# Hybrid block: RMS norm, gMLP branch, attention branch, gated merge, output projection

A Trainium2 kernel in raw Bass, and a series of changes to it. Each change is traced through the code, then its result is given.

The kernel runs four phases: normalise and project the input, the gMLP branch, the attention branch, and a gated merge with residual, final norm and output. Matrix operands are split into a rounded part (`hi`, mostly scalar engine; the vector engine for the `w_in` weights) and a remainder (`lo`, vector engine), and the tensor engine sums three products in PSUM. The `w_o_gmlp`, `w_o_sb` and `w_out` pieces of 256 columns pass through three carried buffers that later also hold `pa`, `x_sb` and `o_sb`. Each engine runs its own instruction stream, and counting semaphores such as `w_loaded`, `w_hi_done`, `w_lo_done` and `merged` order loads, rounding, subtraction and products. The last phase handles eight chunks of 256 positions, the first of which also prepares the `w_out` pieces.

## The inputs

The reference program's inputs, by name, type and shape:

~~~text
x: float32 [1, 2048, 1024]
norm_in: float32 [1, 1024]
w_in: float32 [1, 1024, 9216]
norm_v: float32 [1, 1024]
w_s: float32 [1, 8, 128, 128]
b_s: float32 [1, 8, 128]
w_o_gmlp: float32 [1, 1024, 1024]
w_o_sb: float32 [1, 1024, 1024]
w_out: float32 [1, 1024, 1024]
norm_final: float32 [1024]
~~~

## The kernel

This version passes the check below. Parts that the changes do not touch are left out, as marked.

~~~python
from contextlib import ExitStack
import concourse.bass as bass
from concourse import mybir
from concourse.alu_op_type import AluOpType as ALU
ACT = mybir.ActivationFunctionType
F32 = mybir.dt.float32
F32R = mybir.dt.float32r
P = 128
D = 1024
S = 2048
KT = D // P
NT = S // P
CW = 512
NC = S // CW
HEADS = 8
GROUPS = 8
EPS = 1e-6
SCALE = float(P) ** -0.5
MASKED = -1e30
WT = 2 * P
BANKS = 8
class Scope:
    def __init__(self, nc, memory, prefix):
        self.nc, self.memory, self.prefix, self.used = nc, memory, prefix, []
    def clear(self):
        self.nc.clear_and_free_semaphores(self.used)
        self.nc.all_engine_barrier()
    def sb(self, name, shape, dt=F32):
        return self.memory.enter_context(self.nc.sbuf_tensor(f"{self.prefix}_{name}", shape, dt))
    def ps(self, name, shape):
        return self.memory.enter_context(self.nc.psum_tensor(f"{self.prefix}_{name}", shape, F32))
    def sem(self, name):
        self.used.append(self.nc.alloc_semaphore(name=f"{self.prefix}_{name}"))
        return self.used[-1]
    def sems(self, name, n):
        return [self.sem(f"{name}{i}") for i in range(n)]
def wait_past(eng, sem, count):
    if not (isinstance(count, int) and count == 0):
        eng.wait_ge(sem, count)
def turns_from_first(eng, turns, body):
    body(0)
    with eng.Fori(1, turns) as t:
        body(t)
class Projection:
# ... lines 45 to 54 left out
    def start(self, reader):
        for i in range(BANKS):
            reader.sem_inc(self.free[i], 1)
    def load(self, sp, turn, b, pieces):
        wait_past(sp, self.w_ready[b], turn)
        for dst, src in pieces:
            sp.dma_start(dst, src).then_inc(self.w_loaded[b], 16)
    def by_rows(self, b, weights, at):
        return [(self.stage[:, b, h * KT // 2:(h + 1) * KT // 2, :],
                 weights[:, h * KT // 2:(h + 1) * KT // 2, bass.ds(at, WT)]) for h in range(2)]
# ... lines 65 to 89 left out
def norm_and_project(nc, x, norm_in, w_in, w_o_gmlp, s, carried):
    x_t = x.rearrange("a (t p) d -> (a t) p d", p=P)
    w_k = w_in.rearrange("a (k p) f -> p (a k) f", p=P)
    U, VA, ZA, Q, K, VB, ZB, GA, GB = (i * D for i in range(9))
# ... lines 94 to 96 left out
    UZ = KT // 2
    PER = D // WT // 2
    TURNS = UZ + PER * len(single)
    with ExitStack() as memory:
# ... lines 101 to 128 left out
        def _(sp):
            sp.dma_start(x_sb[:, 0], x_t[0]).then_inc(x_loaded[0], 16)
            sp.dma_start(x_sb[:, 1], x_t[1]).then_inc(x_loaded[1], 16)
            sp.dma_start(gain[:, :], norm_in[0:1, :].to_broadcast([P, D])).then_inc(gain_loaded, 16)
            for b in range(2):
                pj.load(sp, 0, b, [(pj.stage[:, b, :, 0:P], w_k[:, :, b * P:(b + 1) * P]),
# ... lines 135 to 172 left out
        def _(act):
            def sum_squares(t, b):
                act.wait_ge(x_loaded[b], 16 * t + 16)
                act.activation(o_sb[:, 2 * b:2 * b + 2].rearrange("p a c -> p (a c)"), x_sb[:, b], ACT.Square,
                               accum_out=sq_sum[:, b:b + 1]).then_inc(squared[b], 1)
# ... lines 178 to 212 left out
            for n, (_, func, dst) in enumerate(single):
                before = UZ + n * PER
                def one_output(t):
                    for b in range(2):
                        for i in range(BANKS):
                            m, c = divmod(i, NC)
                            row = ((2 * t + b) * 2 + m) * P
                            step = 2 * (t + before) + b
                            act.wait_ge(pj.full[b][i], t + (before + 1))
                            wait_past(act, stored[i], 16 * (step - (0 if i < NC else 2 * UZ)))
                            act.activation(o_sb[:, i], banks[i][:, :], func).then_inc(pj.free[i], 1)
# ... lines 224 to 234 left out
        def _(dve):
# ... lines 236 to 251 left out
            for b in range(2):
                dve.sem_inc(lo_done[b], 1)
            dve.wait_ge(gain_loaded, 16)
            mean(0, 0)
            scale(0, 0)
# ... lines 257 to 268 left out
            def split(t):
                for b in range(2):
                    pj.split(dve, t, b)
# ... lines 272 to 288 left out
N_CARRIED = 3
PW = 2 * P
PT = PW // P
NPW = S // PW
def w_piece(w, n):
    return w.rearrange("a (k p) f -> p (a k) f", p=P)[:, :, n * WT:(n + 1) * WT]
def round_weights(act, pieces, n, hi_done):
    stage, hi, _, loaded, count = pieces[n]
    act.wait_ge(loaded, count)
    act.activation(hi, stage, ACT.Copy).then_inc(hi_done, 1)
def rest_weights(dve, pieces, n, hi_done, lo_done):
    stage, hi, lo, _, _ = pieces[n]
    dve.wait_ge(hi_done, n + 1)
    dve.tensor_tensor(lo, stage, hi.bitcast(F32), ALU.subtract).then_inc(lo_done, 1)
def gate_and_project_a(nc, norm_v, w_s, b_s, w_o_gmlp, s, carried):
# ... lines 304 to 307 left out
    with ExitStack() as memory:
# ... lines 309 to 313 left out
        bias = sc.sb("bias", [P, GROUPS, P])
        gain = sc.sb("gain", [P, GROUPS])
        va = sc.sb("va", [P, 2, GROUPS, P])
        uz = sc.sb("uz", [P, 2, GROUPS, P])
# ... lines 318 to 330 left out
        p_ps = [sc.ps(f"p_ps{n}", [P, CW]) for n in range(4)]
        w_loaded, bias_loaded, gain_loaded, zeroed, ident_done, half_set, masked, w_turned, w_hi_done, w_done = (
            sc.sem(n) for n in ("w_loaded", "bias_loaded", "gain_loaded", "zeroed", "ident_done", "half_set",
                                "masked", "w_turned", "w_hi_done", "w_done"))
        wo_loaded = sc.sem("wo_loaded")
        wo_hi_done, wo_lo_done = sc.sem("wo_hi_done"), sc.sem("wo_lo_done")
        turned, squared, mean_done, rms_done, v_hi_done, v_lo_done, mixed, gained, biased, y_done, y_hi_done, \
            y_lo_done = (sc.sem(n) for n in (
# ... lines 339 to 349 left out
        N_WO = D // WT
        wo_pieces = [(carried.as_weights(n % 3), wo_hi[:, :, n * WT:(n + 1) * WT], wo_lo[:, :, n * WT:(n + 1) * WT],
                      *((wo_loaded, 16 * n) if n else (carried.wo_a_loaded, 16))) for n in range(N_WO)]
        @block.sync
        def _(sp):
            def load_tile(tile, b, at):
                first = isinstance(tile, int) and tile < 2
                if not first:
                    sp.wait_ge(turned, tile - 1)
# ... lines 359 to 362 left out
            def snap(x):
                return x if isinstance(x, int) else sp.snap(x)
            def load_wo(n):
                if n >= 2:
                    sp.wait_ge(wo_loaded, 16 * (n - 1))
                if n >= 3:
                    sp.wait_ge(wo_lo_done, n - 2)
                sp.dma_start(wo_pieces[n][0], w_piece(w_o_gmlp, n)).then_inc(wo_loaded, 16)
            sp.dma_start(va[:, 0], va_n[:, :, 0:P]).then_inc(va_loaded[0], 16)
            sp.dma_start(w_sb[:, :, :], w_s[0].rearrange("g t s -> t g s")).then_inc(w_loaded, 16)
            sp.dma_start(va[:, 1], va_n[:, :, P:2 * P]).then_inc(va_loaded[1], 16)
            with nc.allow_non_contiguous_dma(reason="1024 gains, one to a partition"):
                sp.dma_start(gain[:, :], norm_v[0].rearrange("(g c) -> c g", c=P)).then_inc(gain_loaded, 16)
            sp.dma_start(bias[:, :, :].rearrange("p g t -> p (g t)"),
                         b_s.rearrange("a g t -> a (g t)").to_broadcast([P, D])).then_inc(bias_loaded, 16)
            sp.dma_start(uz[:, 0], uz_n[:, :, 0:P]).then_inc(uz_loaded[0], 16)
            sp.dma_start(uz[:, 1], uz_n[:, :, P:2 * P]).then_inc(uz_loaded[1], 16)
            for n in range(1, N_WO):
                load_wo(n)
            def body(t, last):
                for b in range(2):
                    at = snap((2 * t + b) * PW)
                    ats = [snap((2 * t + b + 1) * PW + n * P) for n in range(PT)]
                    wait_past(sp, stored[b], 16 * t)
                    sp.dma_start(gate[:, b], ga_k[:, :, bass.ds(at, PW)]).then_inc(gate_loaded[b], 16)
                    if not (last and b == 1):
                        for n in range(PT):
                            load_tile(PT * (2 * t + b + 1) + n, n, ats[n])
            per_two_chunks(sp, body)
            sp.wait_ge(wo_lo_done, N_WO)
            for n, name in enumerate(("q_T", "k_T")):
                sp.dma_start(carried.buffer[n][:, :], s[name][0:P, :]).then_inc(carried.q_k_loaded, 16)
# ... lines 395 to 408 left out
            def add_bias(tile, b):
                pool.wait_ge(gained, tile + 1)
                pool.tensor_tensor(y[:, b], y[:, b], bias[:, :, :], ALU.add).then_inc(biased, 1)
# ... lines 412 to 420 left out
        def _(act):
            def sum_squares(tile, b):
                act.wait_ge(turned, tile + 1)
                act.activation(squares[:, :], v_ps[:, :], ACT.Square,
                               accum_out=sq_sum[:, b:b + 1]).then_inc(squared, 1)
            def round_v(tile, b):
                act.wait_ge(rms_done, tile + 1)
                if not isinstance(tile, int) or tile >= 2:
                    act.wait_ge(mixed, tile - 1)
                act.activation(v_hi[:, b], v_ps[:, :], ACT.Copy, scale=inv_rms[:, b:b + 1])\
                    .then_inc(v_hi_done, 1)
            def round_y(tile, b, chunk, cb):
                act.wait_ge(y_done, tile + 1)
                if not isinstance(chunk, int) or chunk >= 2:
                    act.wait_ge(full, KT * chunk - KT)
                act.activation(ya_hi[:, cb, :, b * P:(b + 1) * P], y[:, b], ACT.Copy).then_inc(y_hi_done, 1)
            act.wait_ge(w_turned, 1)
            act.activation(wT_hi[:, :, :].rearrange("p g t -> p (g t)"), m_ps[:, :], ACT.Copy).then_inc(w_hi_done, 1)
            sum_squares(0, 0)
            round_v(0, 0)
            round_weights(act, wo_pieces, 0, wo_hi_done)
            sum_squares(1, 1)
            round_v(1, 1)
            round_y(0, 0, 0, 0)
            round_weights(act, wo_pieces, 1, wo_hi_done)
            round_y(1, 1, 0, 0)
            for n in range(2, N_WO):
                round_weights(act, wo_pieces, n, wo_hi_done)
            def body(t, last):
                for b in range(2):
                    chunk = 2 * t + b
                    if not (last and b == 1):
                        nxt = PT * (chunk + 1)
                        sum_squares(nxt, 0)
                        round_v(nxt, 0)
                        sum_squares(nxt + 1, 1)
                        round_y(nxt, 0, chunk + 1, 1 - b)
                        round_v(nxt + 1, 1)
                        round_y(nxt + 1, 1, chunk + 1, 1 - b)
                    at = chunk * PW
                    act.wait_ge(gated, KT * chunk + KT)
                    act.dma_start(pa_k[:, :, bass.ds(at, PW)], gate[:, b]).then_inc(stored[b], 16)
            per_two_chunks(act, body)
            for b in range(2):
                act.wait_ge(stored[b], 16 * (NPW // 2))
        @block.vector
        def _(dve):
# ... lines 468 to 475 left out
            def gain_mix(tile, b):
                dve.wait_ge(mixed, tile + 1)
                dve.tensor_tensor(y[:, b], m_ps[:, :].rearrange("p (g t) -> p g t", g=GROUPS),
                                  gain[:, :].unsqueeze(2).to_broadcast([P, GROUPS, P]), ALU.mult)\
                    .then_inc(gained, 1)
            def times_uz(tile, b, loads):
                dve.wait_ge(biased, tile + 1)
                dve.wait_ge(uz_loaded[b], 16 * loads)
                dve.tensor_tensor(y[:, b], y[:, b], uz[:, b], ALU.mult).then_inc(y_done, 1)
            def rest_y(tile, b, cb):
                dve.wait_ge(y_hi_done, tile + 1)
                dve.tensor_tensor(ya_lo[:, cb, :, b * P:(b + 1) * P], y[:, b],
                                  ya_hi[:, cb, :, b * P:(b + 1) * P].bitcast(F32), ALU.subtract)\
                    .then_inc(y_lo_done, 1)
            dve.wait_ge(w_hi_done, 1)
            dve.tensor_tensor(wT_lo[:, :, :].rearrange("p g t -> p (g t)"), m_ps[:, :],
                              wT_hi[:, :, :].rearrange("p g t -> p (g t)").bitcast(F32), ALU.subtract)\
                .then_inc(w_done, 1)
            dve.wait_ge(gain_loaded, 16)
            mean(0, 0)
            rest_v(0, 0)
            rest_weights(dve, wo_pieces, 0, wo_hi_done, wo_lo_done)
            mean(1, 1)
            rest_v(1, 1)
            gain_mix(0, 0)
            times_uz(0, 0, 1)
            rest_y(0, 0, 0)
            gain_mix(1, 1)
            rest_weights(dve, wo_pieces, 1, wo_hi_done, wo_lo_done)
            times_uz(1, 1, 1)
            rest_y(1, 1, 0)
            for n in range(2, N_WO):
                rest_weights(dve, wo_pieces, n, wo_hi_done, wo_lo_done)
            def body(t, last):
                for b in range(2):
                    chunk = 2 * t + b
                    def apply_gate(k):
                        if k == 0:
                            dve.wait_ge(gate_loaded[b], 16 * t + 16)
                        dve.wait_ge(full, KT * chunk + (k + 1))
                        dve.tensor_tensor(gate[:, b, k], p_ps[k % 4][:, 0:PW], gate[:, b, k], ALU.mult)\
                            .then_inc(gated, 1)
                    if last and b == 1:
                        for k in range(KT):
                            apply_gate(k)
                        continue
                    nxt, cb = PT * (chunk + 1), 1 - b
                    mean(nxt, 0)
                    apply_gate(0)
                    rest_v(nxt, 0)
                    apply_gate(1)
                    gain_mix(nxt, 0)
                    apply_gate(2)
                    times_uz(nxt, 0, chunk + 2)
                    mean(nxt + 1, 1)
                    apply_gate(3)
                    rest_y(nxt, 0, cb)
                    rest_v(nxt + 1, 1)
                    apply_gate(4)
                    gain_mix(nxt + 1, 1)
                    apply_gate(5)
                    times_uz(nxt + 1, 1, chunk + 2)
                    apply_gate(6)
                    rest_y(nxt + 1, 1, cb)
                    apply_gate(7)
            per_two_chunks(dve, body)
        @block.tensor
        def _(pe):
# ... lines 544 to 568 left out
            def body(t, last):
                for b in range(2):
                    chunk = 2 * t + b
                    def project(k):
                        if k == 0:
                            pe.wait_ge(y_lo_done, PT * chunk + PT)
                        if isinstance(chunk, int) and chunk == 0 and k % 2 == 0:
                            pe.wait_ge(wo_lo_done, k // 2 + 1)
                        if not (isinstance(chunk, int) and chunk == 0 and k < 4):
                            pe.wait_ge(gated, KT * chunk + (k - 3))
                        out, ks = p_ps[k % 4][:, 0:PW], slice(k * P, (k + 1) * P)
                        for j in range(KT):
                            pe.matmul(out, wo_hi[:, j, ks], ya_hi[:, b, j], start=(j == 0), stop=False)
                            pe.matmul(out, wo_hi[:, j, ks], ya_lo[:, b, j], start=False, stop=False)
                            mm = pe.matmul(out, wo_lo[:, j, ks], ya_hi[:, b, j], start=False, stop=(j == KT - 1))
                        mm.then_inc(full, 1)
                    nxt = PT * (chunk + 1)
                    mixes = {} if last and b == 1 else {
                        0: lambda: turn(nxt, 0, chunk + 2), 2: lambda: mix(nxt, 0),
                        3: lambda: turn(nxt + 1, 1, chunk + 2), 5: lambda: mix(nxt + 1, 1)}
                    for k in range(KT):
                        if k in mixes:
                            mixes[k]()
                        project(k)
            per_two_chunks(pe, body)
QT = CW // P
NSUP = NT // QT
ZW = CW
Z_BANKS = 3
Y_BANKS = 2
AHEAD = 3
T_BANKS = 3
W_LAG = 0
QK_WEIGHT, QK_REST = 1, 3
SPLIT_PLACES = (4, 8, 12), (1, 2, 3, 5)
SPLITS = [("q", 0), ("q", 1), ("q", 2), ("k", 0), ("k", 1), ("q", 3), ("k", 2), ("k", 3)]
EARLY_SPLITS = 3
# ... lines 606 to 612 left out
def z_pieces(sup):
    return [("Z", i, at, min(ZW, (i + 1) * P - at)) for i in range(sup * QT, (sup + 1) * QT)
            for at in reversed(range(0, (i + 1) * P, ZW))]
# ... lines 616 to 629 left out
    def logits(*sups):
        return [(e, e[3] // P) for sup in sups for e in z_pieces(sup)]
    def splits(first, last):
        return [(("QK", part), QK_WEIGHT) for part in range(first, last)]
# ... lines 634 to 677 left out
def attention(nc, w_o_sb, s, carried):
    PIECES = sum(len(z_pieces(n)) for n in range(NSUP))
    PRODUCTS = sum(len(b_steps(n)) for n in range(NSUP))
    STEPS = NT // QT + PRODUCTS
    FIRST = sum(len(z_pieces(n)) for n in range(NSUP - 1))
    W_BUFS = 4
    RESTS = 4
    assert PRODUCTS % W_BUFS == 0
    with ExitStack() as memory:
# ... lines 687 to 717 left out
        def t_bank(t):
            return t_ps[t % T_BANKS]
        def last_user(n, a_head, buffers):
            return max(m for m in range(-a_head, n) if m % a_head % buffers == n % buffers)
        def copied(eng, h, t):
            if t >= 0 or not first_head(h):
                eng.wait_ge(lo_copied, STEPS * h + (t + 1))
        def product_of(e):
            return [k for k in kinds if k[0] == "B"].index(e)
        def buffer_free(eng, h, k):
            if not isinstance(h, int) or PRODUCTS * h + k >= W_BUFS:
                eng.wait_ge(product, PRODUCTS * h + (k - W_BUFS + 1))
        def steps_until(sup):
            return max(n + 1 for n, e in enumerate(kinds) if e[:2] == ("B", sup))
        V_READ = max(n + 1 for n, e in enumerate(kinds) if e[0] == "V")
        ALL = [e for n in range(NSUP) for e in z_pieces(n)]
        early = ALL[:FIRST]
        def pieces_before(i):
            return sum(e[1] < i for e in ALL)
        def quarter(part):
            which, n = SPLITS[part]
            return ((q_in, q_hi, q_lo) if which == "q" else (k_in, k_hi, k_lo)), slice(n * CW, (n + 1) * CW)
        def splits_for(sup):
            return max(SPLITS.index((which, n)) + 1 for which in "qk" for n in range(sup + 1))
        def first_head(h):
            return isinstance(h, int) and h == 0
        def products_until(sup):
            return sum(len(b_steps(n)) for n in range(sup + 1))
# ... lines 746 to 758 left out
            def body(h, last):
                row = h * P if isinstance(h, int) else sp.snap(h * P)
                nxt = (h + 1) * P if isinstance(h, int) else sp.snap((h + 1) * P)
                if not last:
                    load_qk(h + 1)
                if not first_head(h):
                    store_last(h - 1)
                for sup in range(NSUP):
                    n = sup % 2
                    cols = slice(sup * CW, (sup + 1) * CW)
                    wait_past(sp, y_done[n], 2 * h + sup // 2)
                    sp.dma_start(zb[n][:, :], s["zb_T"][bass.ds(row, P), cols]).then_inc(zb_loaded[n], 16)
                    if sup >= 1:
                        m = (sup - 1) % 2
                        sp.wait_ge(y_done[m], 2 * h + ((sup - 1) // 2 + 1))
                        sp.dma_start(s["yb_T"][bass.ds(row, P), (sup - 1) * CW:sup * CW], y[m][:, :])\
                            .then_inc(stored[m], 16)
                    if sup == 0 and not last:
                        sp.wait_ge(turned, STEPS * h + V_READ)
                        sp.dma_start(v_in[:, :], s["vb_T"][bass.ds(nxt, P), :]).then_inc(v_loaded, 16)
                    if sup == 0 and last:
                        sp.wait_ge(qk_done, len(SPLITS) * HEADS)
                        sp.wait_ge(turned, STEPS * h + V_READ)
                        for n in range(N_CARRIED):
                            sp.dma_start(carried.as_weights(n), w_piece(w_o_sb, n)).then_inc(carried.wo_b_loaded, 16)
# ... lines 784 to 803 left out
            def body(h, last):
                for e, n in places(head_order(last)):
                    if e[0] == "W" and e[1] >= NT - QT:
                        weights(*e[1:], h, FIRST + n)
                    elif e[0] == "W":
                        weights(*e[1:], h + 1, FIRST + n - PIECES)
# ... lines 810 to 813 left out
        def _(act):
# ... lines 815 to 839 left out
            def body(h, last):
                for e, n in places(head_order(last)):
                    if e[0] == "Z" and e[1] >= NT - QT:
                        sigmoids(*e[1:], h, FIRST + n)
                    elif e[0] == "Z":
                        sigmoids(*e[1:], h + 1, FIRST + n - PIECES)
                    elif e[0] == "QK":
                        split_qk(h + 1, e[1])
                    elif e[0] in "VB":
                        copy_hi(h, e, n)
            def copy_hi(h, e, t):
# ... lines 851 to 855 left out
                else:
                    k, c0 = product_of(e), max(0, e[2] - QT * e[1]) * P
                    buffer_free(act, h, k)
                    act.activation(wT_hi[k % W_BUFS][:, c0:], t_bank(t)[:, c0:], ACT.Copy).then_inc(hi_copied, 1)
# ... lines 860 to 866 left out
        def _(dve):
# ... lines 868 to 882 left out
            def copy_lo(h, e, t):
# ... lines 884 to 888 left out
                else:
                    n, c0 = product_of(e) % W_BUFS, max(0, e[2] - QT * e[1]) * P
                    dve.tensor_tensor(wT_lo[n][:, c0:], t_bank(t)[:, c0:], wT_hi[n][:, c0:].bitcast(F32),
                                      ALU.subtract).then_inc(lo_copied, 1)
            def body(h, last):
                for e, n in places(head_order(last)):
                    if e[0] == "W" and e[1] >= NT - QT:
                        scan(*e[1:], h, FIRST + n)
                    elif e[0] == "W":
                        scan(*e[1:], h + 1, FIRST + n - PIECES)
                    elif e[0] == "QK":
                        split_qk(h + 1, e[1])
                    elif e[0] in "VB":
                        copy_lo(h, e, n)
                    elif e[0] == "Y":
                        sup, m = e[1], e[1] % 2
                        dve.wait_ge(product, PRODUCTS * h + products_until(sup))
                        dve.wait_ge(zb_loaded[m], 32 * h + 16 * (sup // 2 + 1))
                        wait_past(dve, stored[m], 32 * h + 16 * (sup // 2))
                        dve.tensor_tensor(y[m][:, :], y_ps[sup % Y_BANKS][:, :], zb[m][:, :], ALU.mult).then_inc(y_done[m], 1)
# ... lines 909 to 920 left out
        def _(pe):
            def logits(i, at, width, h, n):
                before = last_user(n, PIECES, Z_BANKS)
                if before >= 0 or not first_head(h):
                    pe.wait_ge(z_read, PIECES * h + (before + 1))
                qs = slice(i * P, (i + 1) * P)
                out, ks = z_ps[n % Z_BANKS][:, 0:width], slice(at, at + width)
# ... lines 928 to 935 left out
            def body(h, last):
                for e, n in places(head_order(last)):
                    if e[0] == "Z" and e[1] >= NT - QT:
                        if e == z_pieces(NSUP - 1)[0]:
                            pe.wait_ge(qk_done, len(SPLITS) * h + len(SPLITS))
                        logits(*e[1:], h, FIRST + n)
                    elif e[0] == "Z":
                        sup = e[1] // QT
                        if e == z_pieces(sup)[0]:
                            pe.wait_ge(qk_done, len(SPLITS) * h + (len(SPLITS) + splits_for(sup)))
                        logits(*e[1:], h + 1, FIRST + n - PIECES)
                    elif e[0] in "VB":
                        copied(pe, h, last_user(n, STEPS, T_BANKS))
                        bank = t_bank(n)
                        if e == ("V", 0):
                            pe.wait_ge(v_loaded, 16 * h + 16)
                        for j in range(QT):
                            out = bank[:, j * P:(j + 1) * P]
                            if e[0] == "V":
                                at = (e[1] * QT + j) * P
                                ins = pe.transpose(out, v_in[:, at:at + P], ident[:, :])
                            elif e[2] <= QT * e[1] + j:
                                i, kt = QT * e[1] + j, e[2]
                                if kt == 0:
                                    pe.wait_ge(weighted, PIECES * h + pieces_before(i + 1))
                                ins = pe.transpose(out, slot[i][:, kt * P:(kt + 1) * P], ident[:, :])
                        ins.then_inc(turned, 1)
                    elif e[0] == "P":
                        _, sup, kt = e
                        bank = y_ps[sup % Y_BANKS]
                        c0 = max(0, kt - QT * sup) * P
                        copied(pe, h, kinds.index(("B", sup, kt)))
                        if kt == 0:
                            wait_past(pe, y_done[(sup - Y_BANKS) % 2], 2 * h + (sup - Y_BANKS) // 2 + 1)
                        ks, hi, lo = slice(kt * P, (kt + 1) * P), wT_hi[n % W_BUFS], wT_lo[n % W_BUFS]
                        pe.matmul(bank[:, c0:], v_hi[:, ks], hi[:, c0:], start=(kt == 0), stop=False)
                        pe.matmul(bank[:, c0:], v_hi[:, ks], lo[:, c0:], start=False, stop=False)
                        pe.matmul(bank[:, c0:], v_lo[:, ks], hi[:, c0:], start=False,
                                  stop=(('B', sup, kt) == b_steps(sup)[-1])).then_inc(product, 1)
            pe.wait_ge(consts, 2)
            for n, e in enumerate(early):
                if e == z_pieces(e[1] // QT)[0]:
                    pe.wait_ge(qk_done, splits_for(e[1] // QT))
                logits(*e[1:], 0, n)
            per_head(pe, body)
def merge_and_project_out(nc, x, w_o_sb, w_out, norm_final, out, s, carried):
    x_t = x.rearrange("a (t p) d -> (a t) p d", p=P)
    out_t = out.rearrange("a (t p) d -> (a t) p d", p=P)
    yb_k, gb_k, pa_k = (s[n].rearrange("(k p) s -> p k s", p=P) for n in ("yb_T", "gb_T", "pa_T"))
    HALVES = D // CW
    WF_AFTER = {3: 0, 6: 1, KT: 2, KT + 1: 3}
    with ExitStack() as memory:
        sc = Scope(nc, memory, "b")
        wo_hi, wo_lo, wf_hi, wf_lo = (sc.sb(n, [P, KT, D], F32R) for n in ("wo_hi", "wo_lo", "wf_hi", "wf_lo"))
        y_in = sc.sb("y_in", [P, KT, PW])
        y_hi = sc.sb("y_hi", [P, KT, PW], F32R)
        y_lo = sc.sb("y_lo", [P, KT, PW], F32R)
        gate = sc.sb("gate", [P, KT, PW])
        pa = carried.as_weights(2)
        m_hi = sc.sb("m_hi", [P, KT, PW], F32R)
        m_lo = sc.sb("m_lo", [P, KT, PW], F32R)
        x_sb = carried.as_tiles(0)
        o_sb = carried.as_tiles(1)
        gain = sc.sb("gain", [P, D])
        sq_sum, mean_sq, inv_rms = (sc.sb(n, [P, PT]) for n in ("sq_sum", "mean_sq", "inv_rms"))
        minus_half = sc.sb("minus_half", [P, 1])
        p_ps = [sc.ps(f"p_ps{n}", [P, CW]) for n in range(4)]
        acc = [sc.ps(f"acc{n}", [P, D]) for n in range(PT)]
        gain_loaded, half_set = sc.sem("gain_loaded"), sc.sem("half_set")
        w_loaded = sc.sem("w_loaded")
        w_hi_done, w_lo_done = sc.sem("w_hi_done"), sc.sem("w_lo_done")
        y_loaded, gate_loaded, pa_loaded = (sc.sem(n) for n in ("y_loaded", "gate_loaded", "pa_loaded"))
        y_hi_done, y_lo_done = sc.sem("y_hi_done"), sc.sem("y_lo_done")
# ... lines 1009 to 1014 left out
        N_WO = D // WT
        buffer_of = [*range(N_CARRIED), *((n - N_CARRIED) % 2 for n in range(N_CARRIED, 2 * N_WO))]
        pieces = []
        for n in range(2 * N_WO):
            hi, lo = (wo_hi, wo_lo) if n < N_WO else (wf_hi, wf_lo)
            cols = slice(n % N_WO * WT, (n % N_WO + 1) * WT)
            loaded = (w_loaded, 16 * (n + 1 - N_CARRIED)) if n >= N_CARRIED else (carried.wo_b_loaded, 16 * N_CARRIED)
            pieces.append((carried.as_weights(buffer_of[n]), hi[:, :, cols], lo[:, :, cols], *loaded))
        @block.sync
        def _(sp):
            def snap(v):
                return v if isinstance(v, int) else sp.snap(v)
            def load_x(c, n, tile):
                wait_past(sp, o_done[n], c)
                sp.dma_start(x_sb[:, n], x_t[bass.ds(tile, 1)].rearrange("a p d -> p (a d)"))\
                    .then_inc(x_loaded[n], 16)
            def load_y(c, at):
                wait_past(sp, y_lo_done, c)
                sp.dma_start(y_in[:, :, :], yb_k[:, :, bass.ds(at, PW)]).then_inc(y_loaded, 16)
            def load_gate(c, at):
                wait_past(sp, m_lo_done, KT * c)
                sp.dma_start(gate[:, :, :], gb_k[:, :, bass.ds(at, PW)]).then_inc(gate_loaded, 16)
            def load_pa(c, at):
                wait_past(sp, merged, KT * c)
                sp.dma_start(pa[:, :, :], pa_k[:, :, bass.ds(at, PW)]).then_inc(pa_loaded, 16)
            def load_weights(n):
                if n > N_CARRIED:
                    sp.wait_ge(w_loaded, 16 * (n - N_CARRIED))
                before = max(m for m in range(n) if buffer_of[m] == buffer_of[n])
                sp.wait_ge(w_lo_done, before + 1)
                sp.dma_start(pieces[n][0], w_piece(w_o_sb if n < N_WO else w_out, n % N_WO))\
                    .then_inc(w_loaded, 16)
            load_y(0, 0)
            load_weights(N_CARRIED)
            load_gate(0, 0)
            sp.dma_start(gain[:, :], norm_final.unsqueeze(0).to_broadcast([P, D])).then_inc(gain_loaded, 16)
            sp.wait_ge(w_lo_done, N_CARRIED)
            load_pa(0, 0)
            for n in range(N_WO, 2 * N_WO):
                load_weights(n)
            sp.wait_ge(w_lo_done, 2 * N_WO)
            for n in range(PT):
                load_x(0, n, n)
            with sp.Fori(1, NPW) as c:
                at, tiles = snap(c * PW), [snap(PT * c + n) for n in range(PT)]
                load_y(c, at)
                load_gate(c, at)
                load_pa(c, at)
                for n in range(PT):
                    load_x(c, n, tiles[n])
        @block.gpsimd
        def _(pool):
            pool.memset(minus_half[:, :], -0.5).then_inc(half_set, 1)
            pool.wait_ge(half_set, 1)
            with pool.Fori(0, NPW) as c:
                for n in range(PT):
                    pool.wait_ge(mean_done[n], c + 1)
                    pool.tensor_tensor(inv_rms[:, n:n + 1], mean_sq[:, n:n + 1], minus_half[:, :],
                                       ALU.pow).then_inc(rms_done[n], 1)
        @block.scalar
        def _(act):
            def round_y(c):
                act.wait_ge(y_loaded, 16 * c + 16)
                wait_past(act, full, KT * c)
                act.activation(y_hi[:, :, :], y_in[:, :, :], ACT.Copy).then_inc(y_hi_done, 1)
            def body(c, last):
                for k in range(KT):
                    act.wait_ge(merged, KT * c + (k + 1))
                    if k == 0:
                        for n in range(PT):
                            wait_past(act, full_out[n], c)
                    act.activation(m_hi[:, k], gate[:, k], ACT.Copy).then_inc(m_hi_done, 1)
                    if isinstance(c, int) and c == 0 and k in WF_AFTER:
                        round_weights(act, pieces, N_WO + WF_AFTER[k], w_hi_done)
                if isinstance(c, int) and c == 0:
                    for k in (KT, KT + 1):
                        round_weights(act, pieces, N_WO + WF_AFTER[k], w_hi_done)
                    act.wait_ge(w_lo_done, 2 * N_WO)
                if not last:
                    round_y(c + 1)
                for n in range(PT):
                    act.wait_ge(summed[n], c + 1)
                    wait_past(act, stored[n], 16 * c)
                    act.activation(o_sb[:, n], x_sb[:, n], ACT.Square, accum_out=sq_sum[:, n:n + 1])\
                        .then_inc(squared[n], 1)
                for n in range(PT):
                    act.wait_ge(o_done[n], c + 1)
                    act.dma_start(out_t[bass.ds(PT * c + n, 1)].rearrange("a p d -> p (a d)"), o_sb[:, n])\
                        .then_inc(stored[n], 16)
            for n in range(N_WO):
                if n == N_CARRIED:
                    round_y(0)
                round_weights(act, pieces, n, w_hi_done)
            body(0, False)
            with act.Fori(1, NPW - 1) as c:
                body(c, False)
            body(NPW - 1, True)
            for n in range(PT):
                act.wait_ge(stored[n], 16 * NPW)
        @block.vector
        def _(dve):
            def rest_y(c):
                dve.wait_ge(y_hi_done, c + 1)
                dve.tensor_tensor(y_lo[:, :, :], y_in[:, :, :], y_hi[:, :, :].bitcast(F32), ALU.subtract)\
                    .then_inc(y_lo_done, 1)
            def body(c, last):
                def rest_m(k):
                    dve.wait_ge(m_hi_done, KT * c + (k + 1))
                    dve.tensor_tensor(m_lo[:, k], gate[:, k], m_hi[:, k].bitcast(F32), ALU.subtract)\
                        .then_inc(m_lo_done, 1)
                dve.wait_ge(gate_loaded, 16 * c + 16)
                dve.wait_ge(pa_loaded, 16 * c + 16)
                for k in range(KT):
                    dve.wait_ge(full, KT * c + (k + 1))
                    dve.tensor_tensor(gate[:, k], p_ps[k % 4][:, 0:PW], gate[:, k], ALU.mult).then_inc(gated, 1)
                    dve.wait_ge(gated, KT * c + (k + 1))
                    dve.tensor_tensor(gate[:, k], gate[:, k], pa[:, k], ALU.add).then_inc(merged, 1)
                    if k >= 1:
                        rest_m(k - 1)
                        if isinstance(c, int) and c == 0 and k - 1 in WF_AFTER:
                            rest_weights(dve, pieces, N_WO + WF_AFTER[k - 1], w_hi_done, w_lo_done)
                rest_m(KT - 1)
                if isinstance(c, int) and c == 0:
                    for k in (KT, KT + 1):
                        rest_weights(dve, pieces, N_WO + WF_AFTER[k], w_hi_done, w_lo_done)
                if not last:
                    rest_y(c + 1)
                for n in range(PT):
                    dve.wait_ge(x_loaded[n], 16 * c + 16)
                    dve.wait_ge(full_out[n], c + 1)
                    dve.tensor_tensor(x_sb[:, n], acc[n][:, :], x_sb[:, n], ALU.add).then_inc(summed[n], 1)
                    dve.wait_ge(squared[n], c + 1)
                    dve.tensor_scalar(mean_sq[:, n:n + 1], sq_sum[:, n:n + 1], 1.0 / D, EPS, ALU.mult,
                                      ALU.add).then_inc(mean_done[n], 1)
                    dve.wait_ge(rms_done[n], c + 1)
                    dve.scalar_tensor_tensor(o_sb[:, n], x_sb[:, n], inv_rms[:, n:n + 1], gain[:, :],
                                             ALU.mult, ALU.mult).then_inc(o_done[n], 1)
            for n in range(N_WO):
                if n == N_CARRIED:
                    rest_y(0)
                rest_weights(dve, pieces, n, w_hi_done, w_lo_done)
            dve.wait_ge(gain_loaded, 16)
            body(0, False)
            with dve.Fori(1, NPW - 1) as c:
                body(c, False)
            body(NPW - 1, True)
        @block.tensor
        def _(pe):
            def body(c):
                first = isinstance(c, int)
                pe.wait_ge(y_lo_done, c + 1)
                for k in range(KT):
                    if first and k % 2 == 0:
                        pe.wait_ge(w_lo_done, k // 2 + 1)
                    if not (first and k < 4):
                        pe.wait_ge(gated, KT * c + (k - 3))
                    out_, ks = p_ps[k % 4][:, 0:PW], slice(k * P, (k + 1) * P)
                    for j in range(KT):
                        pe.matmul(out_, wo_hi[:, j, ks], y_hi[:, j], start=(j == 0), stop=False)
                        pe.matmul(out_, wo_hi[:, j, ks], y_lo[:, j], start=False, stop=False)
                        mm = pe.matmul(out_, wo_lo[:, j, ks], y_hi[:, j], start=False, stop=(j == KT - 1))
                    mm.then_inc(full, 1)
                order = [(n, half) for half in range(HALVES) for n in range(PT)] if first else \
                    [(n, half) for n in range(PT) for half in range(HALVES)]
                for n, half in order:
                    if half == 0:
                        wait_past(pe, summed[n], c)
                    if first and n == 0:
                        pe.wait_ge(w_lo_done, N_WO + (half + 1) * N_WO // HALVES)
                    ts, cols = slice(n * P, (n + 1) * P), slice(half * CW, (half + 1) * CW)
                    for k in range(KT):
                        if (n, half) == (0, 0):
                            pe.wait_ge(m_lo_done, KT * c + (k + 1))
                        pe.matmul(acc[n][:, cols], m_hi[:, k, ts], wf_hi[:, k, cols], start=(k == 0), stop=False)
                        pe.matmul(acc[n][:, cols], m_hi[:, k, ts], wf_lo[:, k, cols], start=False, stop=False)
                        mm = pe.matmul(acc[n][:, cols], m_lo[:, k, ts], wf_hi[:, k, cols], start=False,
                                       stop=(k == KT - 1))
                    if half == HALVES - 1:
                        mm.then_inc(full_out[n], 1)
# ... lines 1194 to 1202 left out
    def add(self):
        self.buffer.append(self.sc.sb(f"buffer{len(self.buffer)}", [P, S]))
    def as_tiles(self, n):
        return self.buffer[n][:, :].rearrange("p (t d) -> p t d", t=2)
    def as_weights(self, n):
        return self.buffer[n][:, :].rearrange("p (k f) -> p k f", k=KT)
def hybrid_block(nc, x, norm_in, w_in, norm_v, w_s, b_s, w_o_gmlp, w_o_sb, w_out, norm_final, out):
    s = {n: nc.dram_tensor(n, [D, S], F32, kind="Internal").ap()
         for n in ("uz_T", "va_T", "q_T", "k_T", "vb_T", "zb_T", "ga_T", "gb_T", "pa_T", "yb_T")}
    with ExitStack() as memory:
# ... lines 1213 to 1219 left out
        attention(nc, w_o_sb, s, carried)
        merge_and_project_out(nc, x, w_o_sb, w_out, norm_final, out, s, carried)
        sc.clear()
_INS = ["x", "norm_in", "w_in", "norm_v", "w_s", "b_s", "w_o_gmlp", "w_o_sb", "w_out", "norm_final"]
def kernel(**inputs):
# ... lines 1225 to 1229 left out
    for name in _INS:
        a = np.ascontiguousarray(inputs[name])
        arrays[f"in_{name}"] = a
        args.append(nc.dram_tensor(f"in_{name}", a.shape, mybir.dt.from_np(a.dtype), kind="ExternalInput").ap())
    out = nc.dram_tensor("out", [1, S, D], F32, kind="ExternalOutput").ap()
# ... lines 1235 to 1238 left out
~~~

## The check

Each version is built for the chip and then run in the instruction-level simulator with its race detector on. The run must end, and the outputs must be finite and agree with the reference within bounds. A version can fail by a data race (a PSUM bank conflict among them), a semaphore race, a deadlock, NaN or inf, wrong values, a read of memory that it has not written, or a refusal by the build. The simulator fills memory that was never written with NaN and refuses most reads of bytes that still belong to an earlier tile.

## Change 1, to the kernel above

~~~diff
--- before.py
+++ after.py
@@ -442,9 +442,8 @@
             sum_squares(1, 1)
             round_v(1, 1)
             round_y(0, 0, 0, 0)
-            round_weights(act, wo_pieces, 1, wo_hi_done)
             round_y(1, 1, 0, 0)
-            for n in range(2, N_WO):
+            for n in range(1, N_WO):
                 round_weights(act, wo_pieces, n, wo_hi_done)
             def body(t, last):
                 for b in range(2):
@@ -501,10 +500,9 @@
             times_uz(0, 0, 1)
             rest_y(0, 0, 0)
             gain_mix(1, 1)
-            rest_weights(dve, wo_pieces, 1, wo_hi_done, wo_lo_done)
             times_uz(1, 1, 1)
             rest_y(1, 1, 0)
-            for n in range(2, N_WO):
+            for n in range(1, N_WO):
                 rest_weights(dve, wo_pieces, n, wo_hi_done, wo_lo_done)
             def body(t, last):
                 for b in range(2):
@@ -983,7 +981,6 @@
     out_t = out.rearrange("a (t p) d -> (a t) p d", p=P)
     yb_k, gb_k, pa_k = (s[n].rearrange("(k p) s -> p k s", p=P) for n in ("yb_T", "gb_T", "pa_T"))
     HALVES = D // CW
-    WF_AFTER = {3: 0, 6: 1, KT: 2, KT + 1: 3}
     with ExitStack() as memory:
         sc = Scope(nc, memory, "b")
         wo_hi, wo_lo, wf_hi, wf_lo = (sc.sb(n, [P, KT, D], F32R) for n in ("wo_hi", "wo_lo", "wf_hi", "wf_lo"))
@@ -1052,6 +1049,7 @@
             load_pa(0, 0)
             for n in range(N_WO, 2 * N_WO):
                 load_weights(n)
+            sp.dma_start(gain[:, :], norm_final.unsqueeze(0).to_broadcast([P, D])).then_inc(gain_loaded, 16)
             sp.wait_ge(w_lo_done, 2 * N_WO)
             for n in range(PT):
                 load_x(0, n, n)
@@ -1084,11 +1082,9 @@
                         for n in range(PT):
                             wait_past(act, full_out[n], c)
                     act.activation(m_hi[:, k], gate[:, k], ACT.Copy).then_inc(m_hi_done, 1)
-                    if isinstance(c, int) and c == 0 and k in WF_AFTER:
-                        round_weights(act, pieces, N_WO + WF_AFTER[k], w_hi_done)
                 if isinstance(c, int) and c == 0:
-                    for k in (KT, KT + 1):
-                        round_weights(act, pieces, N_WO + WF_AFTER[k], w_hi_done)
+                    for n in range(N_WO, 2 * N_WO):
+                        round_weights(act, pieces, n, w_hi_done)
                     act.wait_ge(w_lo_done, 2 * N_WO)
                 if not last:
                     round_y(c + 1)
@@ -1101,9 +1097,8 @@
                     act.wait_ge(o_done[n], c + 1)
                     act.dma_start(out_t[bass.ds(PT * c + n, 1)].rearrange("a p d -> p (a d)"), o_sb[:, n])\
                         .then_inc(stored[n], 16)
+            round_y(0)
             for n in range(N_WO):
-                if n == N_CARRIED:
-                    round_y(0)
                 round_weights(act, pieces, n, w_hi_done)
             body(0, False)
             with act.Fori(1, NPW - 1) as c:
@@ -1131,12 +1126,10 @@
                     dve.tensor_tensor(gate[:, k], gate[:, k], pa[:, k], ALU.add).then_inc(merged, 1)
                     if k >= 1:
                         rest_m(k - 1)
-                        if isinstance(c, int) and c == 0 and k - 1 in WF_AFTER:
-                            rest_weights(dve, pieces, N_WO + WF_AFTER[k - 1], w_hi_done, w_lo_done)
                 rest_m(KT - 1)
                 if isinstance(c, int) and c == 0:
-                    for k in (KT, KT + 1):
-                        rest_weights(dve, pieces, N_WO + WF_AFTER[k], w_hi_done, w_lo_done)
+                    for n in range(N_WO, 2 * N_WO):
+                        rest_weights(dve, pieces, n, w_hi_done, w_lo_done)
                 if not last:
                     rest_y(c + 1)
                 for n in range(PT):
@@ -1149,9 +1142,8 @@
                     dve.wait_ge(rms_done[n], c + 1)
                     dve.scalar_tensor_tensor(o_sb[:, n], x_sb[:, n], inv_rms[:, n:n + 1], gain[:, :],
                                              ALU.mult, ALU.mult).then_inc(o_done[n], 1)
+            rest_y(0)
             for n in range(N_WO):
-                if n == N_CARRIED:
-                    rest_y(0)
                 rest_weights(dve, pieces, n, w_hi_done, w_lo_done)
             dve.wait_ge(gain_loaded, 16)
             body(0, False)
~~~

The change moves both halves of weight piece 1 and of the `w_out` pieces after neighbouring tile work, moves `round_y(0)` and `rest_y(0)` ahead of the `w_o_sb` pieces, and issues a second `gain` load. Two things are to be checked: whether each reordered wait on `w_hi_done` and `w_lo_done` can still be met, and whether every write of `gain` is ordered before `scalar_tensor_tensor` reads it.

Both engines still take the gMLP pieces in order 0 to 3, so `wo_hi_done` and `wo_lo_done` keep their counts. `load_wo(3)` needs `wo_lo_done` 1, and `project(2)` is the first to need 2. In the merge, `round_y(0)` needs `load_y(0, 0)`, the sync queue's first load, and `rest_y(0)` needs `round_y(0)`. Four pieces then bring `w_hi_done` and `w_lo_done` to 4, which meets the `w_lo_done` wait ahead of every `full`. After the `k` loop, piece 4 raises `w_lo_done` to 5 and frees `load_weights(6)`; piece 5 raises it to 6 and frees `load_weights(7)`. Every wait is met.

The first `gain` load needs `w_lo_done` 1, so `gain_loaded` reaches 16 before `body(0, False)`. The second is issued after count 6, raised inside that body, so the writes are ordered. Before the read stands `dve.wait_ge(x_loaded[n], 16 * c + 16)`. `load_x` follows the second load on the same queue, and both span 128 partitions, hence 16 engines. The Trainium skill, "DMA: Bandwidth & Descriptors", says an engine's increment lands only after its earlier writes. Sixteen increments therefore place `gain`.

Verdict: it passes the check.

Result: the version passed the check.

## Change 2, on top of change 1

~~~diff
--- before.py
+++ after.py
@@ -1037,8 +1037,10 @@
             def load_weights(n):
                 if n > N_CARRIED:
                     sp.wait_ge(w_loaded, 16 * (n - N_CARRIED))
-                before = max(m for m in range(n) if buffer_of[m] == buffer_of[n])
-                sp.wait_ge(w_lo_done, before + 1)
+                if n > N_CARRIED + 2:
+                    sp.wait_ge(w_lo_done, n - 1)
+                elif n > N_CARRIED:
+                    sp.wait_ge(w_lo_done, n - N_CARRIED)
                 sp.dma_start(pieces[n][0], w_piece(w_o_sb if n < N_WO else w_out, n % N_WO))\
                     .then_inc(w_loaded, 16)
             load_y(0, 0)
@@ -1049,7 +1051,6 @@
             load_pa(0, 0)
             for n in range(N_WO, 2 * N_WO):
                 load_weights(n)
-            sp.dma_start(gain[:, :], norm_final.unsqueeze(0).to_broadcast([P, D])).then_inc(gain_loaded, 16)
             sp.wait_ge(w_lo_done, 2 * N_WO)
             for n in range(PT):
                 load_x(0, n, n)
~~~

The change replaces the computed `w_lo_done` wait in `load_weights` with fixed counts that depend on `n`, and drops the later of two `gain` loads. Two things are to be checked: whether the load of piece `N_CARRIED` follows the last read of piece 0 in their shared buffer, and whether the load of piece 5 follows `rest_weights` of piece 3.

`buffer_of` puts piece 0 and piece 3 both in carried buffer 0, and `N_CARRIED` is 3. For `n` = 3 neither `n > N_CARRIED + 2` nor `n > N_CARRIED` holds, so `load_weights(3)` has no wait at all. It is the sync queue's second load, right behind `load_y(0, 0)`. The readers of piece 0 are `round_weights` and `rest_weights`. The scalar engine first runs `round_y(0)`, then waits `carried.wo_b_loaded` for 48, a count raised by the loads made during attention. That count does not cover the new write, which raises `w_loaded` to 16. The piece 3 load and the rounding of piece 0 thus touch buffer 0 with nothing between them: a data race that can round the wrong columns.

Piece 5 goes into buffer 0 after piece 3, whose `rest_weights` brings `w_lo_done` to 4. The load waits for 5 - 3 = 2, and the earlier `sp.wait_ge(w_lo_done, N_CARRIED)` gives 3. That is a second fault of the same kind. It is met later, since piece 3 is loaded and piece 0 is read first. The remaining `gain` load still precedes `body(0, False)`.

Verdict: it fails with a data race.

Result: the version failed with a data race.

~~~text
RaceCondition: Single-core race (core 0)
READ(carried_buffer0) without proper synchronization with prior op WRITE(carried_buffer0) that updates b_w_loaded to 16, but this READ only waited on b_w_loaded >= 0 since its last clear or decrement (448 increments before that are not counted). The prior op is SDMA packets on HWDGE queue of SP (qSPDynamicHW) engines 0,1,2,3,4,5,6,7,8,9,10,11,12,13,14,15 (#228 on engine 0).
Prior Instruction I-9394 :  SP DMACopy out=[dt.float32@carried_buffer0_set:[[2048, 128], [256, 8], [1, 256]]] in=[dt.float32@in_w_o_sb_set+768:[[1024, 128], [131072, 8], [1, 256]]] queue=qSPDynamicHW mode=Copy oob_is_err=True cce_op=AluOpType.bypass single_packet=False ant_dge_precooked=True  update:S[b_w_loaded]+=16
[cut]
~~~

## Change 3, to the kernel above

~~~diff
--- before.py
+++ after.py
@@ -1052,6 +1052,7 @@
             load_pa(0, 0)
             for n in range(N_WO, 2 * N_WO):
                 load_weights(n)
+            sp.dma_start(gain[:, :], norm_final.unsqueeze(0).to_broadcast([P, D])).then_inc(gain_loaded, 16)
             sp.wait_ge(w_lo_done, 2 * N_WO)
             for n in range(PT):
                 load_x(0, n, n)
@@ -1084,11 +1085,9 @@
                         for n in range(PT):
                             wait_past(act, full_out[n], c)
                     act.activation(m_hi[:, k], gate[:, k], ACT.Copy).then_inc(m_hi_done, 1)
-                    if isinstance(c, int) and c == 0 and k in WF_AFTER:
-                        round_weights(act, pieces, N_WO + WF_AFTER[k], w_hi_done)
                 if isinstance(c, int) and c == 0:
-                    for k in (KT, KT + 1):
-                        round_weights(act, pieces, N_WO + WF_AFTER[k], w_hi_done)
+                    for n in range(N_WO, 2 * N_WO):
+                        round_weights(act, pieces, n, w_hi_done)
                     act.wait_ge(w_lo_done, 2 * N_WO)
                 if not last:
                     round_y(c + 1)
~~~

The change makes the scalar engine round all `w_out` pieces after its `m_hi` loop, keeps the vector engine's interleaved `rest_weights`, and adds a second `gain` load. Two things are to be checked: whether `w_hi_done` can reach each count that `rest_weights` awaits inside the `k` loop, and whether both writes of `gain` finish before `scalar_tensor_tensor` reads it.

`WF_AFTER` maps 3 to 0, so the vector engine calls `rest_weights` for piece 4 in iteration `k` = 4, after `rest_m(3)`. That call waits for `w_hi_done` 5. The scalar engine has rounded the four `w_o_sb` pieces before `body(0, False)`, so the count stands at 4, and the fifth increment now comes only after its whole `m_hi` loop.

The `m_hi` loop waits for `merged` at `k` + 1. By iteration 4 the vector engine has made five `merged` increments, so the scalar engine finishes `m_hi` for `k` = 0 to 4 and then waits for 6. The sixth increment belongs to vector iteration 5, which stands behind the wait for `w_hi_done` 5. Scalar waits for `merged` 6, vector waits for `w_hi_done` 5, and each is raised only by the other.

For `gain`, the first load brings `gain_loaded` to 16 before the body. The second sits behind `load_weights(6)`, which needs `w_lo_done` 5, while the count is 4. It is never issued, and `scalar_tensor_tensor` is never reached. The kernel cannot end.

Verdict: it deadlocks.

Result: the version deadlocked.

~~~text
DeadlockException: Deadlock detected!
simulate(): machine quiescent with 26 timeline(s) still parked — deadlock:
  core 0 I-10078: parked on SemWait { wait: SyncWait { sync_type: semaphore, id: 165, ant_name: Some("b_w_lo_done"), wait_mode: sem_ge_imm, wait_value: Some(6), wait_reg: None }, receive_overhead_ns: 12 }
  core 0 I-9408: parked on SemWait { wait: SyncWait { sync_type: semaphore, id: 165, ant_name: Some("b_w_lo_done"), wait_mode: sem_ge_imm, wait_value: Some(5), wait_reg: None }, receive_overhead_ns: 0 }
  core 0 I-9463: parked on SemWait { wait: SyncWait { sync_type: semaphore, id: 184, ant_name: Some("b_mean_done0"), wait_mode: sem_ge_reg, wait_value: None, wait_reg: Some("Pool_tmp_9460") }, receive_overhead_ns: 35 }
[cut]
~~~

## Change 4, on top of change 1

This one passes the check and is taken as given; some later changes start from it.

~~~diff
--- before.py
+++ after.py
@@ -1049,7 +1049,6 @@
             load_pa(0, 0)
             for n in range(N_WO, 2 * N_WO):
                 load_weights(n)
-            sp.dma_start(gain[:, :], norm_final.unsqueeze(0).to_broadcast([P, D])).then_inc(gain_loaded, 16)
             sp.wait_ge(w_lo_done, 2 * N_WO)
             for n in range(PT):
                 load_x(0, n, n)
~~~

## Change 5, on top of change 4

~~~diff
--- before.py
+++ after.py
@@ -442,8 +442,9 @@
             sum_squares(1, 1)
             round_v(1, 1)
             round_y(0, 0, 0, 0)
+            round_weights(act, wo_pieces, 1, wo_hi_done)
             round_y(1, 1, 0, 0)
-            for n in range(1, N_WO):
+            for n in range(2, N_WO):
                 round_weights(act, wo_pieces, n, wo_hi_done)
             def body(t, last):
                 for b in range(2):
@@ -1044,11 +1045,11 @@
             load_y(0, 0)
             load_weights(N_CARRIED)
             load_gate(0, 0)
-            sp.dma_start(gain[:, :], norm_final.unsqueeze(0).to_broadcast([P, D])).then_inc(gain_loaded, 16)
             sp.wait_ge(w_lo_done, N_CARRIED)
             load_pa(0, 0)
             for n in range(N_WO, 2 * N_WO):
                 load_weights(n)
+            sp.dma_start(gain[:, :], norm_final.unsqueeze(0).to_broadcast([P, D])).then_inc(gain_loaded, 16)
             sp.wait_ge(w_lo_done, 2 * N_WO)
             for n in range(PT):
                 load_x(0, n, n)
~~~

The change moves the scalar engine's `round_weights` of piece 1 ahead of `round_y(1, 1, 0, 0)` and issues the only `gain` load after the `w_out` loads. Two things are to be checked: whether piece 1 stays in its buffer until the later `rest_weights` reads it, and whether `gain_loaded` can reach 16 without `w_lo_done` counts that come only from `body(0, False)`.

Piece 1 of `wo_pieces` lies in carried buffer 1 and is loaded by `load_wo(1)`, which has no wait of its own. The scalar engine now rounds it before `round_y(1, 1, 0, 0)`, and `rest_weights` waits for `wo_hi_done` 2. The `k_T` load into buffer 1 stands behind `sp.wait_ge(wo_lo_done, N_WO)`, so the piece survives until it is subtracted.

In the merge, the sync queue now reaches the `gain` load only after `load_weights` of pieces 4 to 7. Pieces 4 and 5 need `w_lo_done` 2 and 4, which the four `w_o_sb` pieces supply. Piece 6 reuses piece 4's buffer and needs 5.

The fifth increment is `rest_weights` of piece 4, which the vector engine runs inside `body(0, False)`. Ahead of that body stands `dve.wait_ge(gain_loaded, 16)`, while `gain_loaded` is 0. So sync waits for `w_lo_done` 5 with 4 present, vector waits for the `gain` load queued behind that wait, and the scalar engine waits for `merged` 1. The circle is closed and the kernel deadlocks.

Verdict: it deadlocks.

Result: the version deadlocked.

~~~text
DeadlockException: Deadlock detected!
simulate(): machine quiescent with 54 timeline(s) still parked — deadlock:
  core 0 I-9407: parked on SemWait { wait: SyncWait { sync_type: semaphore, id: 165, ant_name: Some("b_w_lo_done"), wait_mode: sem_ge_imm, wait_value: Some(5), wait_reg: None }, receive_overhead_ns: 0 }
  core 0 I-9462: parked on SemWait { wait: SyncWait { sync_type: semaphore, id: 184, ant_name: Some("b_mean_done0"), wait_mode: sem_ge_reg, wait_value: None, wait_reg: Some("Pool_tmp_9459") }, receive_overhead_ns: 35 }
  core 0 I-9464: parked on DeviceAcquire { device: Engine { engine: Pool, component: WAIT_STAGE }, role: OTHER, parts: DeviceParts { mask: 65535, mode: 0 } }
  core 0 I-9465: parked on DeviceAcquire { device: Engine { engine: Pool, component: WAIT_STAGE }, role: OTHER, parts: DeviceParts { mask: 65535, mode: 0 } }
[cut]
~~~

## Change 6, to the kernel above

~~~diff
--- before.py
+++ after.py
@@ -1149,9 +1149,8 @@
                     dve.wait_ge(rms_done[n], c + 1)
                     dve.scalar_tensor_tensor(o_sb[:, n], x_sb[:, n], inv_rms[:, n:n + 1], gain[:, :],
                                              ALU.mult, ALU.mult).then_inc(o_done[n], 1)
+            rest_y(0)
             for n in range(N_WO):
-                if n == N_CARRIED:
-                    rest_y(0)
                 rest_weights(dve, pieces, n, w_hi_done, w_lo_done)
             dve.wait_ge(gain_loaded, 16)
             body(0, False)
~~~

The change moves the vector engine's `rest_y(0)` ahead of all `w_o_sb` pieces, while the scalar engine's `round_y(0)` stays after piece 2. Two things are to be checked: whether the scalar engine can reach `round_y(0)` and raise `y_hi_done` with no `w_lo_done` increment yet made, and whether `load_y(0, 0)` is issued before the sync queue first waits on `w_lo_done`.

The scalar engine rounds pieces 0, 1 and 2 before `round_y(0)`. Each waits only for `carried.wo_b_loaded` 48, the sum of three 16-count loads issued during attention. The pieces lie in buffers 0, 1 and 2, so none waits for another to be subtracted. `w_hi_done` reaches 3 while `w_lo_done` is 0. `round_y(0)` then needs `y_loaded` 16, and its wait on `full` vanishes because the count is 0. It raises `y_hi_done` to 1, and the vector engine's `rest_y(0)` goes ahead.

`load_y(0, 0)` is the first call on the sync queue, and `wait_past(sp, y_lo_done, c)` is skipped at `c` = 0. The first wait on `w_lo_done`, for 1, comes in the following `load_weights(N_CARRIED)`, so `y_in` is loaded independently of it.

After `rest_y(0)`, `rest_weights` of piece 0 finds its wait for `w_hi_done` 1 already met and raises `w_lo_done` to 1. Piece 3 is then loaded into buffer 0 and `w_loaded` becomes 16. The scalar engine rounds it, and vector finishes with count 4. Each of the four pieces is overwritten only behind its own `w_lo_done` count, so order and data both hold.

Verdict: it passes the check.

Result: the version passed the check.

## Change 7, on top of change 4

~~~diff
--- before.py
+++ after.py
@@ -442,8 +442,9 @@
             sum_squares(1, 1)
             round_v(1, 1)
             round_y(0, 0, 0, 0)
+            round_weights(act, wo_pieces, 1, wo_hi_done)
             round_y(1, 1, 0, 0)
-            for n in range(1, N_WO):
+            for n in range(2, N_WO):
                 round_weights(act, wo_pieces, n, wo_hi_done)
             def body(t, last):
                 for b in range(2):
~~~

The change moves the scalar engine's `round_weights` of piece 1 ahead of `round_y(1, 1, 0, 0)`, while the vector engine's `rest_weights` of that piece stays after `rest_y(1, 1, 0)`. Two things are to be checked: whether `wo_loaded` reaches 16 without needing work queued behind that `round_weights`, and whether the piece's stage buffer and `wo_hi` columns stay unchanged until `rest_weights` reads them.

`wo_pieces[1]` waits for `wo_loaded` 16. On the sync queue the printed loads from `va` through `uz` are issued without waits, and `load_wo(1)` skips both of its conditions, as 1 is below 2 and 3. `load_wo(2)` waits for `wo_loaded` 16 before it issues, so the count 16 comes from piece 1 alone and means that it has landed. None of this needs `round_y(1, 1, 0, 0)`. The scalar engine therefore passes `round_weights` and goes on to `y_done` 2, which `times_uz(1, 1, 1)` raises without needing piece 1.

Piece 1 uses buffer 1 and columns 256 to 511 of `wo_hi`. `load_wo(2)` fills buffer 2, and `load_wo(3)` fills buffer 0 after `wo_lo_done` 1. The `k_T` load into buffer 1 waits for `wo_lo_done` 4. Pieces 2 and 3 are rounded into columns 512 to 1023. `rest_weights` of piece 1 waits for `wo_hi_done` 2, reached by rounding pieces 0 and 1 in that order, and finds both operands intact. `project(2)`, the first product to read these columns, waits for `wo_lo_done` 2.

Verdict: it passes the check.

Result: the version passed the check.
